# Pipelining of the gated-mix phase by one step on ScalarE and VectorE (loops unrolled), and an earlier normalisation of attention heads on VectorE

A Trainium2 kernel in raw Bass, reviewed for correctness before it was run.

## The reference

~~~python
import jax, jax.numpy as jnp
from jax import lax
import numpy as np
D_MODEL = 1024
BATCH = 1
SEQ = 512
DEPTH = 1
HEAD_DIM = 64
A_HEADS = 8
A_WIDTH = A_HEADS * HEAD_DIM
DECAY_LORA = 64
ICLR_LORA = 64
GATE_LORA = 160
GN_EPS = 64e-5
B_HEADS = 8
B_WIDTH = B_HEADS * HEAD_DIM
MOBA_BLOCK = 256
MOBA_TOP_K = 3
MOBA_Q_CHUNK = 16
FFN_HIDDEN = ((8 * D_MODEL // 3 + 255) // 256) * 256
RMS_EPS = 1e-6
SHIFT_WIDTH = 3 * A_WIDTH + DECAY_LORA + ICLR_LORA + GATE_LORA
PROJ_WIDTH = SHIFT_WIDTH + 3 * B_WIDTH + 2 * D_MODEL
kernel_name = "hybrid_rwkv7_moba_gated_block"
def _split(t, sizes):
    return jnp.split(t, [int(s) for s in np.cumsum(sizes)[:-1]], axis=-1)
def rms_norm(x, g):
    xf = x.astype(jnp.float32)
    y = xf * lax.rsqrt(jnp.mean(xf * xf, axis=-1, keepdims=True) + RMS_EPS)
    return (y * g.astype(jnp.float32)).astype(x.dtype)
def token_shift_mix(p, mu):
    prev = jnp.pad(p, ((0, 0), (1, 0), (0, 0)))[:, :-1]
    return p + mu * (prev - p)
def alibi_slopes(n_heads):
    return jnp.exp2(-8.0 * jnp.arange(1, n_heads + 1, dtype=jnp.float32) / n_heads)
def rwkv7_time_mix(r, k, v, wd, ad, gd, w0, w_decay_up, a0, w_iclr_up, w_gate_up,
                   k_k, k_a, r_k, ln_w, ln_b):
    B_, S_, _ = r.shape
    w_log = -jax.nn.softplus(-(w0 + jnp.tanh(wd) @ w_decay_up)) - 0.5
    decay = jnp.exp(-jnp.exp(w_log.astype(jnp.float32))).astype(r.dtype)
    a = jax.nn.sigmoid(a0 + ad @ w_iclr_up)
    g = jax.nn.sigmoid(gd) @ w_gate_up
    def heads(t):
        return t.reshape(B_, S_, A_HEADS, HEAD_DIM)
    kkf = heads(k * k_k).astype(jnp.float32)
    kk = (kkf / jnp.maximum(jnp.linalg.norm(kkf, axis=-1, keepdims=True), 1e-12)).astype(k.dtype)
    k = k * (1.0 + (a - 1.0) * k_a)
    rh, wh, kh, vh, ah = heads(r), heads(decay), heads(k), heads(v), heads(a)
    def step(state, inp):
        r_t, w_t, k_t, v_t, kk_t, a_t = inp
        sa = jnp.einsum('bhij,bhj->bhi', state, -kk_t)
        state = (state * w_t[:, :, None, :]
                 + sa[..., None] * (kk_t * a_t)[:, :, None, :]
                 + v_t[..., None] * k_t[:, :, None, :])
        y_t = jnp.einsum('bhij,bhj->bhi', state, r_t)
        return state, y_t
    xs = tuple(jnp.moveaxis(t, 1, 0) for t in (rh, wh, kh, vh, kk, ah))
    s0 = jnp.zeros((B_, A_HEADS, HEAD_DIM, HEAD_DIM), r.dtype)
    _, y = lax.scan(step, s0, xs)
    y = jnp.moveaxis(y, 0, 1)
    yf = y.astype(jnp.float32)
    mean = jnp.mean(yf, axis=-1, keepdims=True)
    var = jnp.mean(jnp.square(yf - mean), axis=-1, keepdims=True)
    y = ((yf - mean) * lax.rsqrt(var + GN_EPS)).astype(r.dtype).reshape(B_, S_, A_WIDTH)
    y = y * ln_w + ln_b
    bonus = jnp.sum(rh * kh * r_k, axis=-1, keepdims=True) * vh
    return (y + bonus.reshape(B_, S_, A_WIDTH)) * g
def moba_attention(q, k, v):
    B_, S_, _ = q.shape
    scale = HEAD_DIM ** -0.5
    def heads(t):
        return t.reshape(B_, S_, B_HEADS, HEAD_DIM).transpose(0, 2, 1, 3)
    q, k, v = heads(q), heads(k), heads(v)
    nb = -(-S_ // MOBA_BLOCK)
    pad = ((0, 0), (0, 0), (0, nb * MOBA_BLOCK - S_), (0, 0))
    kb = jnp.pad(k, pad).reshape(B_, B_HEADS, nb, MOBA_BLOCK, HEAD_DIM)
    vb = jnp.pad(v, pad).reshape(B_, B_HEADS, nb, MOBA_BLOCK, HEAD_DIM)
    k_mean = jnp.mean(kb.astype(jnp.float32), axis=3)
    gate = jnp.einsum('bhsd,bhnd->bhsn', q.astype(jnp.float32), k_mean)
    q_block = jnp.arange(S_) // MOBA_BLOCK
    fully_past = jnp.arange(nb)[None, :] < q_block[:, None]
    gate = jnp.where(fully_past, gate, -jnp.inf)
    n_sel = min(MOBA_TOP_K, nb)
    _, idx = lax.top_k(gate, n_sel)
    slopes = alibi_slopes(B_HEADS)
    gather_blocks = jax.vmap(jax.vmap(lambda blocks, ids: blocks[ids]))
    def chunk_fn(args):
        q_c, idx_c, t0 = args
        t = t0 + jnp.arange(MOBA_Q_CHUNK, dtype=jnp.int32)
        blk = t0 // MOBA_BLOCK
        k_sel = gather_blocks(kb, idx_c)
        v_sel = gather_blocks(vb, idx_c)
        s_sel = jnp.einsum('bhcd,bhcjkd->bhcjk', q_c, k_sel).astype(jnp.float32) * scale
        pos_sel = idx_c[..., None] * MOBA_BLOCK + jnp.arange(MOBA_BLOCK, dtype=jnp.int32)
        dist_sel = (t[:, None, None] - pos_sel).astype(jnp.float32)
        valid = jnp.arange(n_sel) < jnp.minimum(blk, n_sel)
        s_sel = jnp.where(valid[:, None], s_sel - slopes.reshape(1, -1, 1, 1, 1) * dist_sel, -jnp.inf)
        k_own = lax.dynamic_index_in_dim(kb, blk, axis=2, keepdims=False)
        v_own = lax.dynamic_index_in_dim(vb, blk, axis=2, keepdims=False)
        s_own = jnp.einsum('bhcd,bhkd->bhck', q_c, k_own).astype(jnp.float32) * scale
        dist_own = t[:, None] - (blk * MOBA_BLOCK + jnp.arange(MOBA_BLOCK, dtype=jnp.int32))[None, :]
        s_own = jnp.where(dist_own >= 0,
                          s_own - slopes.reshape(1, -1, 1, 1) * dist_own.astype(jnp.float32),
                          -jnp.inf)
        n_past = n_sel * MOBA_BLOCK
        scores = jnp.concatenate([s_sel.reshape(*s_sel.shape[:3], n_past), s_own], axis=-1)
        p = jax.nn.softmax(scores, axis=-1).astype(v_sel.dtype)
        p_sel = p[..., :n_past].reshape(s_sel.shape)
        p_own = p[..., n_past:]
        return (jnp.einsum('bhcjk,bhcjkd->bhcd', p_sel, v_sel)
                + jnp.einsum('bhck,bhkd->bhcd', p_own, v_own))
    n_chunks = S_ // MOBA_Q_CHUNK
    def to_chunks(t):
        return jnp.moveaxis(t.reshape(B_, B_HEADS, n_chunks, MOBA_Q_CHUNK, *t.shape[3:]), 2, 0)
    t0s = jnp.arange(n_chunks, dtype=jnp.int32) * MOBA_Q_CHUNK
    out = lax.map(chunk_fn, (to_chunks(q), to_chunks(idx), t0s))
    out = jnp.moveaxis(out, 0, 2).reshape(B_, B_HEADS, S_, HEAD_DIM)
    return out.transpose(0, 2, 1, 3).reshape(B_, S_, B_WIDTH)
def setup_inputs(seed: int = 0) -> dict:
    key = jax.random.key(seed)
    ks = jax.random.split(key, 22)
    L = DEPTH
    f32 = jnp.float32
    def nrm(k, shape, scale):
        return jax.random.normal(k, shape, f32) * scale
    return {
        "x": nrm(ks[0], (BATCH, SEQ, D_MODEL), 1.0),
        "norm_mix_g": 1.0 + nrm(ks[1], (L, D_MODEL), 0.02),
        "w_in": nrm(ks[2], (L, D_MODEL, PROJ_WIDTH), D_MODEL ** -0.5),
        "mu_shift": jax.random.uniform(ks[3], (L, SHIFT_WIDTH), f32),
        "w0": jax.random.uniform(ks[4], (L, A_WIDTH), f32, -6.0, 0.0),
        "w_decay_up": nrm(ks[5], (L, DECAY_LORA, A_WIDTH), 0.5 * DECAY_LORA ** -0.5),
        "a0": nrm(ks[6], (L, A_WIDTH), 0.5),
        "w_iclr_up": nrm(ks[7], (L, ICLR_LORA, A_WIDTH), ICLR_LORA ** -0.5),
        "w_gate_up": nrm(ks[8], (L, GATE_LORA, A_WIDTH), GATE_LORA ** -0.5),
        "k_k": 0.85 + nrm(ks[9], (L, A_WIDTH), 0.05),
        "k_a": 1.0 + nrm(ks[10], (L, A_WIDTH), 0.05),
        "r_k": nrm(ks[11], (L, A_HEADS, HEAD_DIM), 0.1),
        "ln_x_w": 1.0 + nrm(ks[12], (L, A_WIDTH), 0.02),
        "ln_x_b": nrm(ks[13], (L, A_WIDTH), 0.02),
        "w_up_a": nrm(ks[14], (L, A_WIDTH, D_MODEL), A_WIDTH ** -0.5),
        "w_up_b": nrm(ks[15], (L, B_WIDTH, D_MODEL), B_WIDTH ** -0.5),
        "w_o": nrm(ks[16], (L, D_MODEL, D_MODEL), D_MODEL ** -0.5),
        "norm_ffn_g": 1.0 + nrm(ks[17], (L, D_MODEL), 0.02),
        "w_ffn_in": nrm(ks[18], (L, D_MODEL, 2 * FFN_HIDDEN), D_MODEL ** -0.5),
        "w_ffn_out": nrm(ks[19], (L, FFN_HIDDEN, D_MODEL), FFN_HIDDEN ** -0.5),
        "norm_final_g": 1.0 + nrm(ks[20], (D_MODEL,), 0.02),
    }
def reference(x, norm_mix_g, w_in, mu_shift, w0, w_decay_up, a0, w_iclr_up, w_gate_up,
              k_k, k_a, r_k, ln_x_w, ln_x_b, w_up_a, w_up_b, w_o, norm_ffn_g,
              w_ffn_in, w_ffn_out, norm_final_g):
    for l in range(DEPTH):
        h = rms_norm(x, norm_mix_g[l])
        proj = h @ w_in[l]
        shift_part, q_b, k_b, v_b, gate_a, gate_b = _split(
            proj, [SHIFT_WIDTH, B_WIDTH, B_WIDTH, B_WIDTH, D_MODEL, D_MODEL])
        shift_part = token_shift_mix(shift_part, mu_shift[l])
        r_a, k_a_in, v_a, wd, ad, gd = _split(
            shift_part, [A_WIDTH, A_WIDTH, A_WIDTH, DECAY_LORA, ICLR_LORA, GATE_LORA])
        y_a = rwkv7_time_mix(r_a, k_a_in, v_a, wd, ad, gd, w0[l], w_decay_up[l], a0[l],
                             w_iclr_up[l], w_gate_up[l], k_k[l], k_a[l], r_k[l],
                             ln_x_w[l], ln_x_b[l]) @ w_up_a[l]
        y_b = moba_attention(q_b, k_b, v_b) @ w_up_b[l]
        mixed = jax.nn.sigmoid(gate_a) * y_a + jax.nn.sigmoid(gate_b) * y_b
        x = x + mixed @ w_o[l]
        h = rms_norm(x, norm_ffn_g[l])
        g_ff, u_ff = _split(h @ w_ffn_in[l], [FFN_HIDDEN, FFN_HIDDEN])
        x = x + (jax.nn.silu(g_ff) * u_ff) @ w_ffn_out[l]
    return rms_norm(x, norm_final_g)
_drawn_inputs = setup_inputs
def setup_inputs(seed=0):
    import zlib
    import numpy as np
    out = dict(_drawn_inputs(seed))
    spreads = {}
    factors = {'norm_mix_g': 3.801,
     'w_decay_up': 7.212,
     'k_k': 27.079,
     'k_a': 3.041,
     'ln_x_w': 61.998,
     'ln_x_b': 59.278,
     'norm_ffn_g': 11.659,
     'norm_final_g': 8.763}
    for name, (base, spread) in spreads.items():
        noise = np.random.default_rng([zlib.crc32(name.encode()), seed]).standard_normal(out[name].shape)
        drawn = base * np.exp(spread * noise) if base else spread * noise
        out[name] = __import__('jax').numpy.asarray(drawn.astype(out[name].dtype))
    for name, factor in factors.items():
        out[name] = (out[name] * factor).astype(out[name].dtype)
    return out
~~~

## The kernel before

This version passed the check below.

Parts that the change does not touch are left out, as marked.

~~~python
from contextlib import ExitStack
import concourse.bass as bass
from concourse import mybir
F32 = mybir.dt.float32
F32R = mybir.dt.float32r
U32 = mybir.dt.uint32
ALU = mybir.AluOpType
ACT = mybir.ActivationFunctionType
AX = mybir.AxisListType
P = 128
D = 1024
T = 512
KD = D // P
TT = T // P
HD = 64
AW = 512
NP_ = AW // P
NH = AW // HD
GL = 160
GH = GL // 2
F = 2816
FT = F // P
RMS_EPS = 1e-6
GN_EPS = 64e-5
CDEC = 0.6065306597126334
BIG = 1e30
LEVELS = [2, 4, 8, 16, 32, 64]
C_R, C_K, C_V = 0, 512, 1024
C_WD, C_GD = 1536, 1664
C_Q = 1824
C_KB, C_VB = C_Q + 512, C_Q + 1024
C_GA = C_Q + 1536
C_GB = C_GA + D
U_LORA = 0
U_RKV = 3
U_QK = 15
U_VB = 23
U_GATE = 27
U_UP = 43
U_WO = 51
U_FI = 59
U_FO = 103
N_UNITS = U_FO + FT
N_SHIFT = 15
RKV_TILE = [4, 5, 6, 7, 0, 1, 2, 3, 8, 9, 10, 11]
VB_BANK = [0, 5, 6, 7]
NRAW = 4
NSPL = 2
PC = {}
# ... lines 50 to 54 left out
NPAR = _at
def build(nc, x, norm_mix_g, w_in, mu_shift, w0, w_decay_up, a0, w_iclr_up, w_gate_up, k_k, k_a, r_k,
# ... lines 57 to 61 left out
    with ExitStack() as ctx:
# ... lines 63 to 73 left out
        def sem(name):
            return ctx.enter_context(nc.semaphore(name))
        PS = ctx.enter_context(nc.psum_tensor("PS", [P, 8, 512], F32))
# ... lines 77 to 79 left out
        qk_dram = nc.dram_tensor("qk_scratch", (2 * NP_, P, T), F32).ap()
# ... lines 81 to 127 left out
        PR = sb("PR", [P, 2, 4, P])
# ... lines 129 to 133 left out
        X = sb("X", [P, NP_, P])
# ... lines 135 to 164 left out
        PT = sb("PT", [P, 2, TT, P])
# ... lines 166 to 170 left out
        at[0] = mixed
        mixT_hi = sb("mixT_hi", [P, KD, T], F32R)
        mixT_lo = sb("mixT_lo", [P, KD, T], F32R)
        gmul = sb("gmul", [P, 2, 2, T])
        msum = sb("msum", [P, 2, T])
        at[0] = base
        act_hi = sb("act_hi", [P, FT, T], F32R)
# ... lines 178 to 183 left out
        at[0] = at_gates
        gates = sb("gates", [P, KD, 2, T])
        at[0] = base
        xn2 = sb("xn2", [P, TT, D])
# ... lines 188 to 196 left out
        w_lo_ready = sem("w_lo_ready")
        w_used = sem("w_used")
        prow_zero = sem("prow_zero")
        par_loaded = sem("par_loaded")
# ... lines 201 to 288 left out
        gates_stored = sem("gates_stored")
        sgate_ready = sem("sgate_ready")
        gmul_ready = sem("gmul_ready")
        msum_ready = sem("msum_ready")
        mixhi_ready = sem("mixhi_ready")
        mixlo_ready = sem("mixlo_ready")
        x_again = sem("x_again")
        x2_ready = sem("x2_ready")
# ... lines 297 to 316 left out
        def unit_width(u):
            return KD * GH if isinstance(u, int) and u in (U_LORA + 1, U_LORA + 2) else 1024
        def shift_bank(u):
            return 4 + u % 2 if u else 0
# ... lines 321 to 324 left out
        def _(sp):
# ... lines 326 to 330 left out
            def load_cols(u, fourth, w, c0, n=P, k0=0):
# ... lines 332 to 334 left out
                for h in range(2):
                    sp.dma_start(dst[:, 4 * h:4 * h + 4, :], src[:, 4 * h:4 * h + 4, bass.ds(c0, n)])\
                      .then_inc(w_loaded[slot], 16)
            def load_rows(u, fourth, w, r0):
                slot = start_unit(u, fourth)
                for h in range(2):
                    sp.dma_start(wraw[:, slot, 512 * h:512 * h + 512],
                                 w[bass.ds(r0, P), 512 * h:512 * h + 512]).then_inc(w_loaded[slot], 16)
            for t in range(TT):
                sp.dma_start(xt[:, t, :], xd[:, t, :]).then_inc(x_loaded[t], 16)
# ... lines 345 to 378 left out
            for t in range(TT):
                sp.dma_start(x2[:, t, :], xd[:, t, :]).then_inc(x_again, 16)
            with sp.Fori(0, KD // 2) as i:
                for m in range(2):
                    u = U_GATE + 4 * i + 2 * m
                    f = U_GATE + 2 * m
                    load_cols(u, f, w_in, C_GA + (2 * i + m) * P)
                    load_cols(u + 1, f + 1, w_in, C_GB + (2 * i + m) * P)
            with sp.Fori(0, KD // 4) as i:
                for m in range(4):
                    slot = start_unit(U_UP + 4 * i + m, U_UP + m)
                    dst = wraw[:, slot, :].rearrange("p (k c) -> p k c", k=8)
                    for h, w in enumerate((w_up_a, w_up_b)):
                        sp.dma_start(dst[:, 4 * h:4 * h + 4, :],
                                     w.rearrange("(k p) c -> p k c", p=P)[:, :, bass.ds((4 * i + m) * P, P)])\
                          .then_inc(w_loaded[slot], 16)
            for k in range(KD):
                load_rows(U_WO + k, U_WO + k, w_o, P * k)
            with sp.Fori(0, FT // 2) as i:
                for j in range(2):
                    u = U_FI + 4 * i + 2 * j
# ... lines 400 to 402 left out
            load_rows(U_FO, U_FO, w_ffn_out, 0)
            with sp.Fori(0, (FT - 2) // 4) as i:
                for j in range(4):
                    load_rows(U_FO + 1 + 4 * i + j, U_FO + 1 + j, w_ffn_out, (4 * i + 1 + j) * P)
            load_rows(U_FO + FT - 1, U_FO + FT - 1, w_ffn_out, (FT - 1) * P)
            sp.wait_ge(w_used, N_UNITS)
            sp.dma_start(gfin[:], norm_final_g.partition_broadcast(P)).then_inc(gfin_loaded, 16)
            for t in range(TT):
# ... lines 411 to 415 left out
        def _(pool):
# ... lines 417 to 480 left out
            def factors(c):
# ... lines 482 to 488 left out
                pool.wait_ge(X_ready, c + 1)
                link(pool.tensor_tensor(X[:], X[:], wide(x63[:]), ALU.subtract))
                pool.tensor_tensor(sg[:], X[:], sg[:], ALU.subtract).then_inc(P_ready, 1)
                pool.wait_ge(rinv_ready, c + 1)
                link(pool.tensor_tensor(kk[:], kk[:], rinv[:], ALU.mult))
# ... lines 494 to 563 left out
            for h in range(2, NH):
                pool.wait_ge(sc_ready, TT * (h - 1))
                pool.tensor_scalar(alibi[:, h % 2, :], alibi[:, h % 2, :], 0.25, None, ALU.mult)\
                    .then_inc(alibi_ready, 1)
            with pool.Fori(0, KD // 2) as i:
                for j in range(2):
                    pool.wait_ge(gmul_ready, 2 * i + j + 3)
                    pool.tensor_tensor(msum[:, j, :], gmul[:, j, 0, :], gmul[:, j, 1, :], ALU.add)\
                        .then_inc(msum_ready, 1)
        @block.scalar
        def _(act):
            def split_hi(u, fourth):
                s = fourth % NRAW
                act.wait_ge(w_loaded[s], (u - fourth % NRAW) // NRAW * 32 + 32 if isinstance(u, int)
                            else (u - s) * (32 // NRAW) + 32)
                if not isinstance(u, int) or u >= NSPL:
                    act.wait_ge(w_used, u - NSPL + 1)
                n = unit_width(u)
                act.activation(w_hi[:, fourth % NSPL, 0:n], wraw[:, s, 0:n], ACT.Copy).then_inc(w_hi_ready, 1)
            def squares(src, junk_, which, t, ready):
                act.wait_ge(*ready)
# ... lines 585 to 594 left out
            for t in range(TT):
                std(t)
            split_hi(0, 0)
            split_hi(1, 1)
            def h_hi(which, name):
                for k in range(KD):
                    act.wait_ge(xT_ready, which * KD + k + 1)
                    if which == 0 and k == 0:
                        act.wait_ge(par_ready, 1)
                    act.activation(hT_hi[:, k, :], PS[:, k, :], ACT.Copy, scale=pc(name, k, 1))\
                       .then_inc(hhi_ready, 1)
            h_hi(0, "g_mix")
            def raw_tile(u):
                act.wait_ge(w_used, u + 1)
                if u >= 2:
                    act.wait_ge(mixed_ready, u - 1)
                act.activation(raw[:, u % 2, 1:T + 1], PS[:, shift_bank(u), :], ACT.Copy).then_inc(raw_ready, 1)
            def lora_inputs():
                act.wait_ge(mixed_ready, U_LORA + 3)
                act.activation(loraT[0:HD, :], lmix[0:HD, 0, :], ACT.Tanh)
                act.activation(loraT[HD:P, :], lmix[HD:P, 0, :], ACT.Copy).then_inc(lora_ready, 1)
                act.activation(gdT[:], lmix[0:GH, 1:3, :], ACT.Sigmoid).then_inc(lora_ready, 1)
            def sigmoids(c):
                act.wait_ge(z_mm, c + 1)
                for p in range(NP_):
                    ins = act.activation(sg[:, p, :], cols(2, "p (a b) -> p a b", b=P)[:, p, :], ACT.Sigmoid,
                                         bias=pc("w0", p, 1))
                ins.then_inc(sg_ready, 1)
# ... lines 623 to 625 left out
                for p in range(NP_):
                    ins = act.activation(aT[:, p, :], cols(3, "p (a b) -> p a b", b=P)[:, p, :], ACT.Sigmoid,
                                         bias=pc("a0", p, 1))
                ins.then_inc(a_ready, 1)
# ... lines 630 to 644 left out
            def tokens(c):
                for i, (dst, bank) in enumerate(((V_tok, 2), (B_tok, 3), (K_tok, 0))):
                    act.wait_ge(tok_mm, 3 * c + i + 1)
                    if c and i == 0:
                        act.wait_ge(s_mm, c)
                        act.wait_ge(y_mm, c)
                    act.activation(dst[:], PS[:, bank, :], ACT.Copy).then_inc(tok_ready, 1)
            def merge(c, li, half):
                b = LEVELS[li]
# ... lines 654 to 657 left out
                if li < 5:
                    act.activation(first(Tm[:, hs, :], b), z[:, 0], ACT.Copy)
                    act.activation(second(TmT[:, hs, :], b), z[:, 1], ACT.Copy).then_inc(T_ready, 1)
                else:
                    act.activation(TmT[0:HD, hs, HD:P], PS[0:HD, 6 + half, 0:256].rearrange("p (h d) -> p h d", d=HD),
                                   ACT.Copy).then_inc(T_ready, 1)
            def minus_u(c):
                for half in range(2):
# ... lines 666 to 669 left out
                    act.activation(U_sb[:, 4 * half:4 * half + 4, :],
                                   PS[:, 6 + half, 0:256].rearrange("p (h d) -> p h d", d=HD), ACT.Copy,
                                   scale=-1.0).then_inc(U_ready, 1)
            def gate_out(c):
                act.wait_ge(gate_mm, c + 1)
                if c:
                    act.wait_ge(ya_ready, c)
                act.activation(gsb[:].rearrange("p a b -> p (a b)"), PS[:, 3, :], ACT.Copy).then_inc(gate_ready, 1)
            def ystd(c):
                act.wait_ge(yvar_ready, c + 1)
# ... lines 680 to 688 left out
            def ya_hi(c):
                act.wait_ge(ya_ready, c + 1)
                if c == TT - 1:
                    for i in range(2):
                        act.wait_ge(qk_stored[i], 16 * NP_)
                act.activation(yaT_hi[:, :, c * P:(c + 1) * P], yT[:], ACT.Copy).then_inc(yahi_ready, 1)
            for u in range(N_SHIFT):
                split_hi(u + 2, u + 2)
                raw_tile(u)
                if u == 3:
# ... lines 699 to 705 left out
            def fill_out(n):
                act.wait_ge(w_used, U_QK + n + 1)
                if n >= 2:
                    act.wait_ge(qk_stored[n % 2], 16 * (n // 2))
                act.activation(stage[:, n % 2, :, T - P:T], cols(1, "p (a b) -> p a b", b=P), ACT.Copy,
                               scale=1.0 if n % 2 else -HD ** -0.5).then_inc(fill_ready, 1)
            for c in range(TT):
                more = c + 1 < TT
                if c:
                    split_hi(U_QK + 2 * c, U_QK + 2 * c)
                    split_hi(U_QK + 2 * c + 1, U_QK + 2 * c + 1)
                tokens(c)
                if c:
# ... lines 719 to 732 left out
                merge(c, 3, 1)
                if more:
                    exps(c + 1)
                for li in range(4, 6):
                    merge(c, li, 0)
                    merge(c, li, 1)
                fill_out(2 * c)
                gate_out(c)
                minus_u(c)
                fill_out(2 * c + 1)
                if not more:
                    split_hi(U_VB, U_VB)
                    split_hi(U_VB + 1, U_VB + 1)
                ystd(c)
            split_hi(U_VB + 2, U_VB + 2)
            y_affine(TT - 1)
            split_hi(U_VB + 3, U_VB + 3)
            ya_hi(TT - 1)
            for j in range(2, 4):
                split_hi(U_VB + j + 2, U_VB + j + 2)
            act.wait_ge(yalo_ready, TT)
            act.wait_ge(w_used, U_VB + 4)
            for t in range(TT):
                act.activation(V_b[:, t, :], PS[:, VB_BANK[t], :], ACT.Copy).then_inc(vb_ready, 1)
            def probs(h, t):
                k = TT * h + t
                n = P * (t + 1)
                act.wait_ge(sc_ready, k + 1)
                if k >= 2:
                    act.wait_ge(pT_mm, k - 1)
                act.activation(Pr[:, k % 2, 0:n], sc[:, k % 2, 0:n], ACT.Exp, bias=nmax[:, h % 2, t:t + 1],
                               scale=-1.0, accum_out=rsum[:, h % 2, t:t + 1]).then_inc(Pr_ready, 1)
            def probs_T(k):
                n = P * (k % TT + 1)
                act.wait_ge(pT_mm, k + 1)
                if k >= 2:
                    act.wait_ge(pv_mm, k - 1)
                act.activation(PT[:, k % 2].rearrange("p a b -> p (a b)")[:, 0:n], PS[:, 4 + k % 2, 0:n], ACT.Copy)\
                   .then_inc(PT_ready, 1)
            def ob_hi(p):
                act.wait_ge(obf_ready, p + 1)
                act.activation(obT_hi[:, p, :], obf[:], ACT.Copy).then_inc(obhi_ready, 1)
            for p in range(NP_):
                for k in range(8 * p, 8 * p + 8):
                    probs(k // TT, k % TT)
                    if k >= 1:
                        probs_T(k - 1)
                    if k % 2:
                        split_hi(U_GATE + k // 2 + 2, U_GATE + k // 2 + 2)
                    if k % 8 == 3 and p:
                        ob_hi(p - 1)
            probs_T(8 * NP_ - 1)
            ob_hi(NP_ - 1)
            act.wait_ge(gates_stored, 2 * KD)
            act.wait_ge(oblo_ready, NP_)
            with act.Fori(0, KD // 4) as i:
                for m in range(4):
                    k = 4 * i + m
                    g = gates[:, bass.ds(k, 1)].rearrange("p a g t -> p (a g) t")
                    act.activation(g, g, ACT.Sigmoid).then_inc(sgate_ready, 1)
                    split_hi(U_UP + 4 * i + m + 2, U_UP + m + 2)
                    act.wait_ge(msum_ready, k + 1)
                    act.activation(mixT_hi[:, bass.ds(k, 1), :], msum[:, m % 2:m % 2 + 1, :], ACT.Copy)\
                       .then_inc(mixhi_ready, 1)
            for k in range(KD):
                split_hi(U_WO + k + 2, U_WO + k + 2)
            for t in range(TT):
                squares(x2, junk2, 1, t, (x2_ready, t + 1))
                std(TT + t)
            h_hi(1, "g_ffn")
            with act.Fori(0, FT // 2) as i:
                for j in range(2):
                    u = U_FI + 4 * i + 2 * j
                    f = U_FI + 2 * j
                    split_hi(u + 2, f + 2)
                    act.wait_ge(w_used, u + 1)
                    act.activation(sgf[:, j, :], PS[:, 2 * j, :], ACT.Sigmoid).then_inc(sgf_ready, 1)
                    split_hi(u + 3, f + 3)
                    act.wait_ge(prod_ready, 2 * i + j + 3)
                    act.activation(act_hi[:, bass.ds(2 * i + j, 1), :], prod[:, j:j + 1, :], ACT.Copy)\
                       .then_inc(acthi_ready, 1)
            with act.Fori(0, (FT - 2) // 4) as i:
                for j in range(4):
                    split_hi(U_FO + 2 + 4 * i + j, U_FO + 2 + j)
            act.wait_ge(w_used, N_UNITS)
            for m in range(1, KD, 2):
                act.activation(zT[:, m, :], PS[:, m, :], ACT.Copy).then_inc(zT_ready, 1)
            for t in range(TT):
                squares(x3, junk3, 2, t, (x3_ready, t + 1))
                std(2 * TT + t)
        @block.vector
        def _(dve):
            n = [0]
            def link(ins):
                n[0] += 1
                ins.then_inc(dve_order, 1)
                dve.wait_ge(dve_order, n[0])
            def split_lo(u, fourth):
                s, q = fourth % NRAW, fourth % NSPL
                dve.wait_ge(w_hi_ready, u + 1)
                n = unit_width(u)
                dve.tensor_tensor(w_lo[:, q, 0:n], wraw[:, s, 0:n], w_hi[:, q, 0:n].bitcast(F32), ALU.subtract)\
                   .then_inc(w_lo_ready, 1)
            def mean_square(which, t):
                k = which * TT + t
                dve.wait_ge(ss_ready, k + 1)
                s = ss[:, which, t:t + 1]
                dve.tensor_scalar(s, s, 1.0 / D, RMS_EPS, ALU.mult, ALU.add).then_inc(ms_ready, 1)
            def norm(src, dst, which, t):
                k = which * TT + t
                dve.wait_ge(std_ready, k + 1)
                r = rstd[:, which, t:t + 1]
                dve.reciprocal(r, r).then_inc(rstd_ready, 1)
                dve.wait_ge(rstd_ready, k + 1)
                if dst is not None:
                    dve.tensor_scalar(dst[:, t, :], src[:, t, :], r, None, ALU.mult).then_inc(xn_ready, 1)
            def h_lo(which, name):
                for k in range(KD):
                    dve.wait_ge(hhi_ready, which * KD + k + 1)
                    dve.scalar_tensor_tensor(out=hT_lo[:, k, :], in0=PS[:, k, :], scalar=pc(name, k, 1),
                                             in1=hT_hi[:, k, :].bitcast(F32), op0=ALU.mult, op1=ALU.subtract)\
                       .then_inc(hlo_ready, 1)
            dve.wait_ge(par_T, 1)
# ... lines 856 to 860 left out
            for t in range(TT):
                norm(xt, xn, 0, t)
            split_lo(0, 0)
            split_lo(1, 1)
            h_lo(0, "g_mix")
            def shift(u):
# ... lines 867 to 875 left out
                dve.wait_ge(raw_ready, u + 1)
                dve.tensor_tensor(rawd[0:np_, j, :], raw[0:np_, j, 0:T], raw[0:np_, j, 1:T + 1], ALU.subtract)\
                   .then_inc(rawd_ready, 1)
                dve.wait_ge(rawd_ready, u + 1)
# ... lines 880 to 897 left out
            def scores(c):
                for q in range(10):
                    dve.wait_ge(score_mm, 10 * c + q + 1)
                    if c and q == 0:
                        dve.wait_ge(y_mm, c)
                    odd = q % 2
# ... lines 904 to 973 left out
            def ya_lo(c):
                cs = slice(c * P, (c + 1) * P)
                dve.wait_ge(yahi_ready, c + 1)
                dve.tensor_tensor(yaT_lo[:, :, cs], yT[:], yaT_hi[:, :, cs].bitcast(F32), ALU.subtract)\
                   .then_inc(yalo_ready, 1)
            dve.wait_ge(zeros_ready, 1)
            for u in range(N_SHIFT):
                split_lo(u + 2, u + 2)
                shift(u)
                if u == 6:
# ... lines 984 to 989 left out
            for c in range(TT):
                more = c + 1 < TT
                if c:
                    split_lo(U_QK + 2 * c, U_QK + 2 * c)
                    split_lo(U_QK + 2 * c + 1, U_QK + 2 * c + 1)
                scores(c)
                first_merge(c)
# ... lines 997 to 1004 left out
                merge(c, 2, 1)
                if more:
                    key_norm2(c + 1)
                merge(c, 3, 0)
                merge(c, 3, 1)
                if c:
                    ya_lo(c - 1)
                for li in range(4, 6):
                    merge(c, li, 0)
                    merge(c, li, 1)
                state_g(c)
                bonus(c)
                if more:
                    state(c)
                y_centre(c)
                y_var(c)
                if not more:
                    split_lo(U_VB, U_VB)
                    split_lo(U_VB + 1, U_VB + 1)
                y_rstd(c)
            split_lo(U_VB + 2, U_VB + 2)
            split_lo(U_VB + 3, U_VB + 3)
            ya_lo(TT - 1)
            for j in range(2, 4):
                split_lo(U_VB + j + 2, U_VB + j + 2)
            def score_bias(h, t):
                k = TT * h + t
                w = P * (t + 1)
                dve.wait_ge(s_done, k + 1)
                dve.wait_ge(alibi_ready, h + 1)
                if k >= 2:
                    dve.wait_ge(Pr_ready, k - 1)
                dve.tensor_tensor_reduce(sc[:, k % 2, 0:w], PS[:, 2 + k % 2, 0:w], alibi[:, h % 2, T - w:T],
                                         1.0, 3e38, ALU.add, ALU.min, nmax[:, h % 2, t:t + 1]).then_inc(sc_ready, 1)
            def attn_out(h):
                dve.wait_ge(Pr_ready, TT * (h + 1))
                dve.reciprocal(rrec[:, h % 2, :], rsum[:, h % 2, :]).then_inc(rrec_ready, 1)
                dve.wait_ge(rrec_ready, h + 1)
                dve.wait_ge(pv_mm, TT * (h + 1))
                if h >= 2 and h % 2 == 0:
                    dve.wait_ge(oT_mm, h // 2)
                dve.tensor_tensor(O_sb[:, :, HD * (h % 2):HD * (h % 2) + HD],
                                  PS[:, 6, 0:256].rearrange("p (t d) -> p t d", d=HD), wide(rrec[:, h % 2, :], HD),
                                  ALU.mult).then_inc(O_ready, 1)
            def ob_lo(p):
                dve.wait_ge(obhi_ready, p + 1)
                dve.tensor_tensor(obT_lo[:, p, :], obf[:], obT_hi[:, p, :].bitcast(F32), ALU.subtract)\
                   .then_inc(oblo_ready, 1)
            def ob_copy(p):
                dve.wait_ge(oT_mm, p + 1)
                dve.tensor_copy(obf[:], PS[:, 7, :]).then_inc(obf_ready, 1)
            for h in range(NH):
                p = h // 2
                for t in range(TT):
                    score_bias(h, t)
                    if t % 2:
                        gate_half = TT * h + t
                        split_lo(U_GATE + gate_half // 2 + 2, U_GATE + gate_half // 2 + 2)
                        dve.wait_ge(w_used, U_GATE + gate_half // 2 + 1)
                        dve.tensor_copy(gates[:, gate_half // 4, gate_half // 2 % 2, :], PS[:, gate_half // 2 % 2, :])\
                           .then_inc(gates_stored, 1)
                    if t == 1 and h:
                        attn_out(h - 1)
                    if t == 3 and h % 2 == 0 and p:
                        ob_copy(p - 1)
                if h % 2 == 1 and p:
                    ob_lo(p - 1)
            attn_out(NH - 1)
            ob_copy(NP_ - 1)
            ob_lo(NP_ - 1)
            dve.memset(ss[:, 0, 0:1], 0.0).then_inc(gmul_ready, 2)
            with dve.Fori(0, KD // 4) as i:
                for m in range(4):
                    k = 4 * i + m
                    split_lo(U_UP + 4 * i + m + 2, U_UP + m + 2)
                    dve.wait_ge(sgate_ready, k + 1)
                    dve.wait_ge(w_used, U_UP + 4 * i + m + 1)
                    dve.tensor_tensor(gmul[:, m % 2], gates[:, bass.ds(k, 1)].rearrange("p a g t -> p (a g) t"),
                                      PS[:, 2 * (m % 2):2 * (m % 2) + 2, :], ALU.mult).then_inc(gmul_ready, 1)
                    dve.wait_ge(mixhi_ready, k + 1)
                    dve.tensor_tensor(mixT_lo[:, bass.ds(k, 1), :], msum[:, m % 2:m % 2 + 1, :],
                                      mixT_hi[:, bass.ds(k, 1), :].bitcast(F32), ALU.subtract)\
                       .then_inc(mixlo_ready, 1)
            for k in range(KD):
                split_lo(U_WO + k + 2, U_WO + k + 2)
            dve.memset(ss[:, 0, 0:1], 0.0).then_inc(prod_ready, 2)
            dve.wait_ge(x_again, 16 * TT)
            dve.wait_ge(w_used, U_WO + KD)
            for t in range(TT):
                dve.tensor_tensor(x2[:, t, :].rearrange("p (a b) -> p a b", a=2),
                                  x2[:, t, :].rearrange("p (a b) -> p a b", a=2), PS[:, 2 * t:2 * t + 2, :],
                                  ALU.add).then_inc(x2_ready, 1)
            for t in range(TT):
                mean_square(1, t)
                norm(x2, xn2, 1, t)
            h_lo(1, "g_ffn")
            with dve.Fori(0, FT // 2) as i:
                for j in range(2):
                    u = U_FI + 4 * i + 2 * j
                    f = U_FI + 2 * j
                    k = 2 * i + j
                    split_lo(u + 2, f + 2)
                    dve.wait_ge(sgf_ready, k + 1)
                    dve.tensor_tensor(gact[:, j, :], sgf[:, j, :], PS[:, 2 * j, :], ALU.mult).then_inc(gact_ready, 1)
                    split_lo(u + 3, f + 3)
                    dve.wait_ge(gact_ready, k + 1)
                    dve.wait_ge(w_used, u + 2)
                    dve.tensor_tensor(prod[:, j, :], gact[:, j, :], PS[:, 2 * j + 1, :], ALU.mult)\
                       .then_inc(prod_ready, 1)
                    dve.wait_ge(acthi_ready, k + 1)
                    dve.tensor_tensor(act_lo[:, bass.ds(k, 1), :], prod[:, j:j + 1, :],
                                      act_hi[:, bass.ds(k, 1), :].bitcast(F32), ALU.subtract)\
                       .then_inc(actlo_ready, 1)
            with dve.Fori(0, (FT - 2) // 4) as i:
                for j in range(4):
                    split_lo(U_FO + 2 + 4 * i + j, U_FO + 2 + j)
            dve.wait_ge(w_used, N_UNITS)
            for m in range(0, KD, 2):
                dve.tensor_copy(zT[:, m, :], PS[:, m, :]).then_inc(zT_ready, 1)
            for t in range(TT):
                dve.wait_ge(z_T, t + 1)
                dve.tensor_tensor(x3[:, t, :].rearrange("p (a b) -> p a b", a=2),
                                  x2[:, t, :].rearrange("p (a b) -> p a b", a=2), PS[:, 2 * t:2 * t + 2, :],
                                  ALU.add).then_inc(x3_ready, 1)
                mean_square(2, t)
            dve.wait_ge(gfin_loaded, 16)
            for t in range(TT):
                norm(None, None, 2, t)
                if t >= 2:
                    dve.wait_ge(out_done[t % 2], 16 * (t // 2))
                dve.scalar_tensor_tensor(out=fin[:, t % 2, :], in0=x3[:, t, :], scalar=rstd[:, 2, t:t + 1],
                                         in1=gfin[:], op0=ALU.mult, op1=ALU.mult).then_inc(fin_ready, 1)
        @block.tensor
        def _(pe):
            def three(out_, a_hi, a_lo, b_hi, b_lo, start, stop):
                pe.matmul(out_, a_hi, b_hi, start=start, stop=False)
                pe.matmul(out_, a_hi, b_lo, start=False, stop=False)
                return pe.matmul(out_, a_lo, b_hi, start=False, stop=stop)
# ... lines 1143 to 1220 left out
            def products(c, li, half):
# ... lines 1222 to 1224 left out
                else:
                    pe.wait_ge(T_first, 2 * c + half + 1)
                    if c and half == 0:
                        pe.wait_ge(yc_ready, c)
                    if c:
# ... lines 1230 to 1239 left out
            def merge(c, li, half):
                b = LEVELS[li]
                k = 12 * c + 2 * li + half
                pe.wait_ge(pr_ready, k + 1)
                if li == 0 and c:
                    pe.wait_ge(U_ready, 2 * (c - 1) + half + 1)
                for i in range(4):
# ... lines 1247 to 1257 left out
            def fill(c, i, k0, nk):
# ... lines 1259 to 1268 left out
                if k == KD - 1:
                    ins.then_inc(w_used, 1)
            def solve(c):
                par_ = c % 2
# ... lines 1273 to 1341 left out
            for u in range(N_SHIFT):
# ... lines 1343 to 1345 left out
                project(u, u, shift_bank(u), GH if u in (U_LORA + 1, U_LORA + 2) else P, fresh=0 if u == 0 else None)\
                    .then_inc(w_used, 1)
                if u == 4:
                    lora(0)
# ... lines 1350 to 1354 left out
            for c in range(TT):
# ... lines 1356 to 1360 left out
                for li in range(6):
# ... lines 1362 to 1365 left out
                    merge(c, li, 1)
                    if more and li == 0:
                        lora(c + 1)
                    if more and li == 1:
                        key_norm(c + 1)
                fill(c, 0, 6, 2)
# ... lines 1372 to 1377 left out
            for j in range(4):
# ... lines 1379 to 1383 left out
                for kk_ in range(2):
                    k = 2 * j + kk_
                    w = slice(512 * kk_, 512 * kk_ + 512)
                    for t in range(TT):
                        ts = slice(t * P, (t + 1) * P)
                        ins = three(PS[:, VB_BANK[t], :], hT_hi[:, k, ts], hT_lo[:, k, ts], w_hi[:, q, w], w_lo[:, q, w],
                                    k == 0, k == KD - 1)
                ins.then_inc(w_used, 1)
            def attn_scores(k):
                h, t = k // TT, k % TT
                r = slice(HD * (h % 2), HD * (h % 2) + HD)
                if t == 0 and h % 2 == 0:
                    pe.wait_ge(qk_loaded[h // 2], 16)
                if k >= 2:
# ... lines 1398 to 1412 left out
            def values(k):
                h, t = k // TT, k % TT
                pe.wait_ge(PT_ready, k + 1)
                if t == 0 and h:
                    pe.wait_ge(O_ready, h)
                for j in range(t + 1):
# ... lines 1419 to 1428 left out
            def gate(k):
# ... lines 1430 to 1444 left out
                if k % 2:
                    ins.then_inc(w_used, 1)
            NK = TT * NH
            attn_scores(0)
            for k in range(NK):
# ... lines 1450 to 1453 left out
                if k:
                    values(k - 1)
                if k % 8 == 2 and k > 8:
                    out_T(k // 8 - 1)
            values(NK - 1)
# ... lines 1459 to 1461 left out
            pe.wait_ge(gates_stored, 2 * KD)
            with pe.Fori(0, KD // 4) as i:
                for m in range(4):
                    u = U_UP + 4 * i + m
                    b = 2 * (m % 2)
                    take(u)
                    pe.wait_ge(gmul_ready, 4 * i + m + 1)
                    project(u, U_UP + m, b, act_=(yaT_hi, yaT_lo), nk=4)
                    project(u, U_UP + m, b + 1, act_=(obT_hi, obT_lo), k0=4, nk=4).then_inc(w_used, 1)
            def by_rows(u, fourth, k, start, stop):
                q = fourth % NSPL
                take(u)
                pe.wait_ge(mixlo_ready, k + 1)
                for t in (2, 3, 0, 1):
                    if k == 0 and t == 0:
                        pe.wait_ge(gmul_ready, KD + 2)
                    ts = slice(t * P, (t + 1) * P)
                    for h in range(2):
                        w = slice(512 * h, 512 * h + 512)
                        ins = three(PS[:, 2 * t + h, :], mixT_hi[:, k, ts], mixT_lo[:, k, ts], w_hi[:, q, w],
                                    w_lo[:, q, w], start, stop)
                ins.then_inc(w_used, 1)
            for k in range(KD):
                by_rows(U_WO + k, U_WO + k, k, k == 0, k == KD - 1)
            pe.wait_ge(x2_ready, TT)
            transposes(1, xn2)
            with pe.Fori(0, FT // 2) as i:
                for j in range(2):
                    k = 2 * i + j
                    for g in range(2):
# ... lines 1492 to 1494 left out
                        if g == 0:
                            pe.wait_ge(prod_ready, k + 1)
                        project(u, f, 2 * j + g, fresh=KD if j == g == 0 else None).then_inc(w_used, 1)
            def down(u, fourth, k, start, stop):
                q = fourth % NSPL
                take(u)
                for m in (4, 5, 6, 7, 0, 1, 2, 3):
                    if start and m == 0:
                        pe.wait_ge(prod_ready, FT + 2)
                    w = slice(m * P, (m + 1) * P)
                    rows = (act_hi[:, k, :], act_lo[:, k, :]) if isinstance(k, int) else \
                        tuple(a[:, bass.ds(k, 1), :].rearrange("p a b -> p (a b)") for a in (act_hi, act_lo))
                    ins = three(PS[:, m, :], w_hi[:, q, w], w_lo[:, q, w], rows[0], rows[1], start, stop)
                ins.then_inc(w_used, 1)
            pe.wait_ge(actlo_ready, 1)
            down(U_FO, U_FO, 0, True, False)
            pe.wait_ge(actlo_ready, FT)
            with pe.Fori(0, (FT - 2) // 4) as i:
                for j in range(4):
                    down(U_FO + 1 + 4 * i + j, U_FO + 1 + j, 4 * i + 1 + j, False, False)
# ... lines 1515 to 1521 left out
_INS = ["x", "norm_mix_g", "w_in", "mu_shift", "w0", "w_decay_up", "a0", "w_iclr_up", "w_gate_up", "k_k", "k_a",
        "r_k", "ln_x_w", "ln_x_b", "w_up_a", "w_up_b", "w_o", "norm_ffn_g", "w_ffn_in", "w_ffn_out", "norm_final_g"]
def kernel(**inputs):
    import numpy as _np
    import concourse.bacc as _bacc
    from concourse import mybir as _mybir
    from concourse.bass_utils import run_bass_kernel_spmd as _run
    nc = _bacc.Bacc("TRN2", target_bir_lowering=False, num_devices=1)
    arrays, args = {}, []
    for name in _INS:
        a = _np.ascontiguousarray(inputs[name])
        arrays[f"in_{name}_dram"] = a
        args.append(nc.dram_tensor(f"in_{name}_dram", a.shape, _mybir.dt.from_np(a.dtype), kind="ExternalInput").ap())
    args.append(nc.dram_tensor("out_0_dram", (1, T, D), _mybir.dt.float32, kind="ExternalOutput").ap())
# ... lines 1536 to 1539 left out
~~~

## The change

In the phase that multiplies the two up-projections by their sigmoid gates, ScalarE and VectorE used to wait within each step for the GpSimd sum of that same step. The change unrolls both loops and delays the hi/lo split of the sum by one step (`mix_hi(k - 1)`, `mix_lo(k - 1)`), so the next gate product and weight split run while GpSimd adds. In the attention loop, `attn_out(h - 1)` moves ahead of the weight split and gate copy at `t == 1`. PE then gets `O_ready` sooner and can start the next head's values.

~~~diff
--- before.py
+++ after.py
@@ -784,17 +784,17 @@
             probs_T(8 * NP_ - 1)
             ob_hi(NP_ - 1)
             act.wait_ge(gates_stored, 2 * KD)
             act.wait_ge(oblo_ready, NP_)
-            with act.Fori(0, KD // 4) as i:
-                for m in range(4):
-                    k = 4 * i + m
-                    g = gates[:, bass.ds(k, 1)].rearrange("p a g t -> p (a g) t")
-                    act.activation(g, g, ACT.Sigmoid).then_inc(sgate_ready, 1)
-                    split_hi(U_UP + 4 * i + m + 2, U_UP + m + 2)
-                    act.wait_ge(msum_ready, k + 1)
-                    act.activation(mixT_hi[:, bass.ds(k, 1), :], msum[:, m % 2:m % 2 + 1, :], ACT.Copy)\
-                       .then_inc(mixhi_ready, 1)
+            def mix_hi(k):
+                act.wait_ge(msum_ready, k + 1)
+                act.activation(mixT_hi[:, k, :], msum[:, k % 2, :], ACT.Copy).then_inc(mixhi_ready, 1)
+            for k in range(KD):
+                act.activation(gates[:, k], gates[:, k], ACT.Sigmoid).then_inc(sgate_ready, 1)
+                split_hi(U_UP + k + 2, U_UP + k + 2)
+                if k:
+                    mix_hi(k - 1)
+            mix_hi(KD - 1)
             for k in range(KD):
                 split_hi(U_WO + k + 2, U_WO + k + 2)
             for t in range(TT):
                 squares(x2, junk2, 1, t, (x2_ready, t + 1))
@@ -1056,36 +1056,37 @@
             for h in range(NH):
                 p = h // 2
                 for t in range(TT):
                     score_bias(h, t)
+                    if t == 1 and h:
+                        attn_out(h - 1)
                     if t % 2:
                         gate_half = TT * h + t
                         split_lo(U_GATE + gate_half // 2 + 2, U_GATE + gate_half // 2 + 2)
                         dve.wait_ge(w_used, U_GATE + gate_half // 2 + 1)
                         dve.tensor_copy(gates[:, gate_half // 4, gate_half // 2 % 2, :], PS[:, gate_half // 2 % 2, :])\
                            .then_inc(gates_stored, 1)
-                    if t == 1 and h:
-                        attn_out(h - 1)
                     if t == 3 and h % 2 == 0 and p:
                         ob_copy(p - 1)
                 if h % 2 == 1 and p:
                     ob_lo(p - 1)
             attn_out(NH - 1)
             ob_copy(NP_ - 1)
             ob_lo(NP_ - 1)
             dve.memset(ss[:, 0, 0:1], 0.0).then_inc(gmul_ready, 2)
-            with dve.Fori(0, KD // 4) as i:
-                for m in range(4):
-                    k = 4 * i + m
-                    split_lo(U_UP + 4 * i + m + 2, U_UP + m + 2)
-                    dve.wait_ge(sgate_ready, k + 1)
-                    dve.wait_ge(w_used, U_UP + 4 * i + m + 1)
-                    dve.tensor_tensor(gmul[:, m % 2], gates[:, bass.ds(k, 1)].rearrange("p a g t -> p (a g) t"),
-                                      PS[:, 2 * (m % 2):2 * (m % 2) + 2, :], ALU.mult).then_inc(gmul_ready, 1)
-                    dve.wait_ge(mixhi_ready, k + 1)
-                    dve.tensor_tensor(mixT_lo[:, bass.ds(k, 1), :], msum[:, m % 2:m % 2 + 1, :],
-                                      mixT_hi[:, bass.ds(k, 1), :].bitcast(F32), ALU.subtract)\
-                       .then_inc(mixlo_ready, 1)
+            def mix_lo(k):
+                dve.wait_ge(mixhi_ready, k + 1)
+                dve.tensor_tensor(mixT_lo[:, k, :], msum[:, k % 2, :], mixT_hi[:, k, :].bitcast(F32), ALU.subtract)\
+                   .then_inc(mixlo_ready, 1)
+            for k in range(KD):
+                split_lo(U_UP + k + 2, U_UP + k + 2)
+                dve.wait_ge(sgate_ready, k + 1)
+                dve.wait_ge(w_used, U_UP + k + 1)
+                dve.tensor_tensor(gmul[:, k % 2], gates[:, k], PS[:, 2 * (k % 2):2 * (k % 2) + 2, :], ALU.mult)\
+                   .then_inc(gmul_ready, 1)
+                if k:
+                    mix_lo(k - 1)
+            mix_lo(KD - 1)
             for k in range(KD):
                 split_lo(U_WO + k + 2, U_WO + k + 2)
             dve.memset(ss[:, 0, 0:1], 0.0).then_inc(prod_ready, 2)
             dve.wait_ge(x_again, 16 * TT)
~~~

## The check

The check is the build for the chip, then a run in the instruction-level simulator with its race detector on. The run must end, and the outputs must be finite and agree with the reference within bounds. The ways it can end:

A. it passes
B. a data race: two accesses to the same memory (SBUF, PSUM or DRAM) that nothing orders, a PSUM bank conflict among them
C. a semaphore race: a wait that different increments can meet, or an increment or clear that is not ordered with a wait and can change what the wait sees
D. deadlock or hang: instructions wait on each other for ever, whether the build finds the cycle, the simulator stops, or the run times out
E. NaN or inf turns up in an output or on the way
F. wrong values: finite, but they differ from the reference by more than the check allows
G. a read of memory that was never written or still holds another tile's data, or an access out of bounds
H. the build refuses the kernel: no space, an operand or instruction that the hardware rules do not allow, or a check of the builder such as low-precision accumulation
I. the chip stops the program with an error

## The review, before the run

**`msum` (two slots).** This place deserves the least trust, because the lag removes slack.
- GpSimd writes slot k%2. ScalarE `mix_hi(k)` and VectorE `mix_lo(k)` read it. GpSimd rewrites it at step k+2 after `pool.wait_ge(gmul_ready, 2 * i + j + 3)`, which for step k+2 is k+5.
- `gmul_ready` starts at 2 from the memset, so k+5 means the product of step k+2 has finished.
- The new VectorE order is product 0, product 1, mix_lo(0), product 2, mix_lo(1), and so on. `mix_lo(k)` sits in trip k+1, ahead of product k+2.
- `mix_lo(k)` itself waits `mixhi_ready, k + 1`, so ScalarE's read is covered as well.
- The remaining link is VectorE program order: the increment of product k+2 follows the completion of `mix_lo(k)`. The Trainium skill's PSUM page calls the VectorE queue strict FIFO. The old loop used the same link, since nobody but PE waits on `mixlo_ready`. A lag of two with two slots would have raced; a lag of one does not.

**`gmul` (two slots).** Product k+2 overwrites what GpSimd read for sum k. Before it, VectorE ran `mix_lo(k)`, which waited for `mix_hi(k)`, which waited `msum_ready, k + 1`. Safe.

**PSUM banks 0–3.** PE step k waits `gmul_ready, 4 * i + m + 1`, which means product k-2 is done, and that product was the last reader of banks 2*(k%2) and the next one. VectorE waits `w_used, U_UP + k + 1` before reading. `by_rows` waits `KD + 2` = 10 = 2 + 8 before touching banks 0–3. The counts are unchanged.

**Deadlock in the mix phase.**
- ScalarE trip k runs the sigmoid, then `split_hi(U_UP+k+2)`, which needs PE unit U_UP+k. That unit needs `split_lo(U_UP+k)` and product k-2, both in VectorE trip k-2.
- `mix_hi(k-1)` needs sum k-1, hence product k-1 in VectorE trip k-1.
- VectorE trip k needs `split_hi` from ScalarE trip k, which precedes `mix_hi(k-1)` there. `mix_lo(k-1)` then needs that `mix_hi`.
- Every edge points to an earlier trip or an earlier place in the same trip.
- At the tail, `mix_hi(7)` and `mix_lo(7)` precede the U_WO+2 splits. Units U_WO and U_WO+1 were split at k = 6 and 7, so PE can start `by_rows`.

**Counts.** `sgate_ready`, `msum_ready`, `mixhi_ready` and `mixlo_ready` each receive 8 increments, and the highest wait is 8. With integer u = 45, the `w_loaded` wait is (45-1)//4*32+32 = 384, which equals the old expression 44*8+32.

**Moved `attn_out(h-1)`.**
- It waits `Pr_ready` and `pv_mm` at 4h, plus `oT_mm` for even heads.
- `values(4h-1)` runs in PE trip 4h. The gate work there concerns unit U_GATE+2h, whose `split_lo` and bank release happened at VectorE k = 4h-3.
- So VectorE's wait does not depend on the `split_lo` or gate copy now placed after it. The old order already waited for the later `gate(4h+1)`.
- The PE trip's inner order is partly hidden, but even a gate running one or two halves ahead needs nothing from VectorE trip 4h+1.

**Bank 6, `O_sb`, `rsum`.** `values(4h)` waits `O_ready, h` before rewriting bank 6. `O_sb` reuse keeps its `oT_mm` wait. `rsum` slot (h-1)%2 is next written by probs of head h+1, behind a later `score_bias`. No protection came from the removed wait on `w_used`.

**Aliased SBUF regions.** The first `gmul` write still follows `sgate_ready` and `w_used` U_UP+1. First writes of `mixT_hi` and `mixT_lo` come no earlier in the dependency order. The following phase still waits `w_used, U_WO + KD`.

**Shapes, dtypes, reads.** `gates[:, k]`, `gmul[:, k % 2]` and the two-bank PSUM slice are all [128, 2, 512]. `mixT_*[:, k, :]` and `msum[:, k % 2, :]` are [128, 512]. The F32R outputs and the bitcast are as before. All eight k are written before `by_rows` reads them. The arithmetic is identical.

Chances: A 91%, B 4%, C 1%, D 2%, E 0%, F 1%, G 0%, H 1%, I 0%.

Forecast: A.

## The result

The version passed the check.

## Which parts matter

Each of these was run through the same check:

- the change without its part at lines 788 to 796 (from `with act.Fori(0, KD // 4) as i:`) of the kernel before: passed the check
- the change without its part at lines 1060 to 1060 (from `if t % 2:`) of the kernel before: deadlocked ("DeadlockException: Deadlock detected! / simulate(): machine quiescent with 18 timeline(s) still parked — deadlock: /   core 0 I-1563: parked on SemWait { wait: SyncWait { sync_type: semaphore, id: 193, ant_name: Some("sc_ready"), wait_mode: sem_ge_imm, wait_value: Some(8), wait_reg: None }, receive_overhead_ns: 4 }")
- the change without its part at lines 1076 to 1087 (from `with dve.Fori(0, KD // 4) as i:`) of the kernel before: passed the check

## Why

The full change passed. All changed code of the mix phase is printed; the helpers `take`, `project` and `start_unit` and part of the attention loop are left out.

**`msum`, two slots.** GpSimd writes slot k%2 and rewrites it in step k+2. That step waits `pool.wait_ge(gmul_ready, 2 * i + j + 3)`, which is k+5 there. The memset gives 2, so k+5 means that product k+2 is done. On VectorE, `mix_lo(k)` sits in trip k+1, before product k+2 in trip k+2. `mix_lo(k)` itself waits `dve.wait_ge(mixhi_ready, k + 1)`, so the ScalarE read is finished too. With a lag of two, product k+2 would precede `mix_lo(k)`, and GpSimd could overwrite the slot before VectorE had read it (not run).

**`gmul`, two slots.** Product k+2 overwrites the operands of sum k. It follows `mix_lo(k)`, which needs `mix_hi(k)`, which waits `act.wait_ge(msum_ready, k + 1)`. A lag of two on both engines would break this link as well (not run).

**PSUM banks 0 to 3.** PE step k waits `pe.wait_ge(gmul_ready, 4 * i + m + 1)`, so product k-2, the last reader of its two banks, is done. `by_rows` waits `KD + 2`, which is 10 = 2 + 8.

**No cycle in the mix phase.** ScalarE trip k needs unit U_UP+k for its weight split. That unit needs `split_lo(U_UP+k)` and product k-2, both in VectorE trip k-2. `mix_hi(k-1)` needs product k-1. VectorE trip k needs the split and sigmoid of ScalarE trip k, both ahead of `mix_hi(k-1)` there, and then that `mix_hi` itself.

Two runs support this by mixing old and new halves; both passed.
- Old ScalarE with new VectorE: `mix_hi(k)` waits for sum k, hence for product k in VectorE trip k. What stands before that product needs no ScalarE work that comes later than that `mix_hi(k)`.
- New ScalarE with old VectorE: `mix_lo(k)` waits in trip k for `mix_hi(k)`. That now stands behind `split_hi(U_UP+k+3)`, which needs unit U_UP+k+1. That unit needs `split_lo` from VectorE trip k-1 and `gmul_ready` at k+2, met by product k-1. Neither stands behind the waiting `mix_lo(k)`.

So neither half depends on the other being changed.

**The tail calls.** `mix_hi(KD - 1)` stands before the U_WO splits. The last of those, `split_hi` at U_WO+9, waits for `w_used` at U_WO+8, hence for `by_rows(7)`, which waits for `mixlo_ready` at 8. Moving the tail call behind that loop would close a cycle (not run).

**The moved `attn_out(h - 1)`.** It waits for `Pr_ready` and `pv_mm` at 4h. `values(4h-1)` stands in PE trip 4h. Unit U_GATE+2h, which the counts suggest is the gate unit of that trip, got its `split_lo` and its free bank at VectorE k = 4h-3. The wait therefore does not hang on the gate copy now placed after it.

**What the deadlocked run shows.** The part left out there is the inserted call, while the old call stays removed. Heads 0 to 6 then have no `attn_out`; only `attn_out(NH - 1)` after the loop remains. In PE trip 5, `values(4)` waits `pe.wait_ge(O_ready, h)` for 1, and nothing before the end of VectorE's loop raises it. `sc_ready` then never reaches 8. Printed waits with that value are GpSimd's alibi loop at h = 3 and `probs` at k = 7; the message does not say which one it names. The run shows that the call is needed, not that its new place is.

**Not settled.** PE's order inside an attention trip (lines 1450 to 1453) and the address map are left out. No run made the lag longer than one step or changed the number of slots, and no run shows whether the change saves time.

## On a chip

The simulator pass leaves open whether VectorE's program order alone keeps `mix_lo(k)`'s read of `msum` ahead of GpSimd's overwrite, since only the later product's increment of `gmul_ready` reports it to GpSimd. The code puts a weight split and that product in between. The stale reads that the Trainium skill's VectorE page reports are for an unsynchronised read after a write on the same engine, a different case; no chip run is shown.

## The review in hindsight

The forecast was right. The step that decided it was the count on `msum`: "`mix_lo(k)` sits in trip k+1, ahead of product k+2", set against GpSimd's wait of k+5. It tied a two-slot buffer to a lag of one and showed where a lag of two would race.

The deadlock trace, "Every edge points to an earlier trip or an earlier place in the same trip", agrees with the full run. The two runs with half of the mix change left out also passed, and the review did not work those cases out.

For the moved call, the review named the left-out PE order and closed it with the unit arithmetic at VectorE k = 4h-3. The pass agrees with it, and no real flaw shows.

## What to carry to other kernels

When a consumer is delayed by one step in a ring of two slots, find the event that frees the slot and check what makes each delayed read finish before it, on every engine that reads; write the wait out with its starting value. Do the same for the last delayed call, which must stand before the waits of the next phase that depend on it. When a call moves inside a loop, check separately that it still runs as often as before and that its waits need nothing now placed behind it. The run that kept the removal of the old call but left out the inserted one deadlocked.
